# A change to a kernel

A Trainium2 kernel in Tile for eight cores. Each change is traced through the code before it is run; then its result is given, and at the end why.

## The inputs

From the reference program:

~~~python
D_MODEL = 1024
BATCH = 1
SEQ = 512
DEPTH = 2
GRID_W = 64
CTX_LEN = 256
HEAD_DIM = 64
N_Q_HEADS = 8
N_KV_HEADS = 2
GQA_GROUP = N_Q_HEADS // N_KV_HEADS
Q_W = N_Q_HEADS * HEAD_DIM
KV_W = N_KV_HEADS * HEAD_DIM
F_GROUPS = 8
F_GROUP_DIM = 64
F_W = F_GROUPS * F_GROUP_DIM
HYB_IN = Q_W + 2 * KV_W + F_W
HYB_OUT = Q_W + F_W
ROPE_HALF = HEAD_DIM // 2
ROPE_THETA = 10000.0
Q_BLOCK = 128
CONV_DIM = D_MODEL
CONV_WIDTH = 31
FFN_DIM = 2816
FFN_CONV_WIDTH = 3
N_EVEN = (DEPTH + 1) // 2
N_ODD = DEPTH // 2
NORM_EPS = 1e-6
LN_EPS = 1e-5
kernel_name = "hybrid_fourier_gqa_conformer_dit"
_drawn_inputs = setup_float32
def setup_float32(seed: int = 0) -> dict:
    key = jax.random.key(0)
    ks = jax.random.split(key, 32)
    D = D_MODEL
    nrm = lambda k, shape, s: jax.random.normal(k, shape, jnp.float32) * s
    return {
        "x": nrm(ks[0], (BATCH, SEQ, D), 1.0),
        "c": nrm(ks[1], (BATCH, D), 1.0),
        "ctx": nrm(ks[2], (BATCH, CTX_LEN, D), 1.0),
        "c_ctx": nrm(ks[3], (D,), 1.0),
        "w_ada": nrm(ks[4], (DEPTH, D, 6 * D), D ** -0.5),
        "b_ada": nrm(ks[5], (DEPTH, 6 * D), 0.02),
        "g_mix": 1.0 + nrm(ks[6], (DEPTH, D), 0.02),
        "g_ffn": 1.0 + nrm(ks[7], (DEPTH, D), 0.02),
        "w_in_hyb": nrm(ks[8], (N_EVEN, D, HYB_IN), D ** -0.5),
        "q_gain": 1.0 + nrm(ks[9], (N_EVEN, HEAD_DIM), 0.02),
        "k_gain": 1.0 + nrm(ks[10], (N_EVEN, HEAD_DIM), 0.02),
        "w_out_hyb": nrm(ks[11], (N_EVEN, HYB_OUT, D), HYB_OUT ** -0.5),
        "w_pw1": nrm(ks[12], (N_ODD, D, 2 * CONV_DIM), D ** -0.5),
        "b_pw1": nrm(ks[13], (N_ODD, 2 * CONV_DIM), 0.02),
        "w_cdw": nrm(ks[14], (N_ODD, CONV_WIDTH, CONV_DIM), CONV_WIDTH ** -0.5),
        "b_cdw": nrm(ks[15], (N_ODD, CONV_DIM), 0.02),
        "ln_g": 1.0 + nrm(ks[16], (N_ODD, CONV_DIM), 0.02),
        "ln_b": nrm(ks[17], (N_ODD, CONV_DIM), 0.02),
        "w_pw2": nrm(ks[18], (N_ODD, CONV_DIM, D), CONV_DIM ** -0.5),
        "b_pw2": nrm(ks[19], (N_ODD, D), 0.02),
        "w_up": nrm(ks[20], (DEPTH, D, 2 * FFN_DIM), D ** -0.5),
        "w_fdw": nrm(ks[21], (DEPTH, FFN_CONV_WIDTH, 2 * FFN_DIM), FFN_CONV_WIDTH ** -0.5),
        "b_fdw": nrm(ks[22], (DEPTH, 2 * FFN_DIM), 0.02),
        "w_down": nrm(ks[23], (DEPTH, FFN_DIM, D), FFN_DIM ** -0.5),
    }
def setup_float32(seed=0):
    import zlib
    import numpy as np
    out = dict(_drawn_inputs(seed))
    spreads = {}
    factors = {'ctx': 3.195,
     'g_mix': 5.769,
     'g_ffn': 2.938,
     'q_gain': 8.0,
     'k_gain': 8.0,
     'b_pw1': 25.416,
     'b_cdw': 24.659,
     'ln_g': 43.594,
     'ln_b': 45.8,
     'b_pw2': 28.682,
     'b_fdw': 3.673}
    for name, (base, spread) in spreads.items():
        noise = np.random.default_rng([zlib.crc32(name.encode()), seed]).standard_normal(out[name].shape)
        drawn = base * np.exp(spread * noise) if base else spread * noise
        out[name] = __import__('jax').numpy.asarray(drawn.astype(out[name].dtype))
    for name, factor in factors.items():
        out[name] = (out[name] * factor).astype(out[name].dtype)
    return out
def setup_inputs():
    return {k: jnp.asarray(v).astype(jnp.bfloat16) for k, v in setup_float32(0).items()}
~~~

## The kernel

This version passes the check below. Parts that the changes do not touch are left out, as marked.

~~~python
import contextlib
import math
import numpy as np
import ml_dtypes
from concourse import mybir, bass
F32 = mybir.dt.float32
F32R = mybir.dt.float32r
BF = mybir.dt.bfloat16
ACT = mybir.ActivationFunctionType
ALU = mybir.AluOpType
AX = mybir.AxisListType
ENG = mybir.EngineType
G = [list(range(8))]
CN = [(0, 1), (1, 3), (3, 5), (5, 8)]
CR = [(0, 2), (2, 4), (4, 6), (6, 7), (7, 8)]
def input_shard_spec():
    return {}
def _rope_tables():
    inv = 1.0 / (10000.0 ** (np.arange(0, 32, 2, dtype=np.float32) / 32))
    inv = np.concatenate([inv, inv])
    row = inv[:, None] * np.arange(8, dtype=np.float32)[None]
    col = inv[:, None] * np.arange(64, dtype=np.float32)[None]
    t = np.concatenate([np.tile(row, (4, 1)), np.tile(col, (4, 1))], 1)
    return np.concatenate([np.cos(t), np.sin(t)], 1).astype(np.float32)
def _rot_t():
    r = np.zeros((128, 128), np.float32)
    for h in range(4):
        b = 32 * h
        for m in range(16):
            r[b + m, b + m + 16] = -1.0
            r[b + 16 + m, b + m] = 1.0
    return np.ascontiguousarray(r.T)
def kernel(tc, ins, outs):
# ... lines 34 to 45 left out
    i2 = np.tile(np.eye(32), (4, 2))
    bfc = nc.inline_tensor(np.concatenate([np.eye(128), np.concatenate([c64, c64], 0), bo, i2, _rot_t()], 1).astype(ml_dtypes.bfloat16), name="bfc")
    def gate_on(inst, on):
        tc.add_manual_dep(inst.ins, on.ins.name, mybir.DependencyInfo(mybir.DependencyClass.Sync, mybir.DependencyReason.DATA), reason="gate")
        return inst
    with contextlib.ExitStack() as stack:
# ... lines 52 to 55 left out
        def T(shape, dt, name, tag=None):
            return pool.tile(shape, dt, name=name, tag=tag or name)
        def TA(shape, dt, name, tag=None):
            return pool_a.tile(shape, dt, name=name, tag=tag or name)
# ... lines 60 to 65 left out
        ident = cst[:, 0:128]
# ... lines 67 to 108 left out
        def warm(n, dst):
            for _ in range(n):
                pe.matmul(dst[:], lhsT=onesb[:], rhs=wrm[:], start=True, stop=True)
        meanb = T([128, 128], BF, "meanb")
        v.memset(meanb[:], 1.0 / 1024)
        m1s = TA([128, 6], F32, "m1s")
        v.memset(m1s[:], 0.0)
        onesr = T([64, 64], F32R, "onesr")
        v.tensor_copy(out=onesr[:], in_=onesb[0:64, 0:64])
        stc = TA([128, 8, 2], F32R, "stc")
        idr = TA([128, 128], F32R, "idr")
        v.tensor_copy(out=idr[:], in_=ident)
        bor = TA([128, 128], F32R, "bor")
        v.tensor_copy(out=bor[:], in_=cst[:, 256:384])
        xt = TA([128, 8, 768], F32R, "xt")
        qk = TA([64, 512], F32R, "qk")
        kf = TA([64, 768], F32R, "kf")
        vt = TA([128, 6, 64], BF, "vt")
        cat = TA([128, 512], BF, "cat")
        vat = T([128, 128], F32, "vat")
        vbt = T([128, 96], F32, "vbt")
        vct = T([128, 2, 16], F32, "vct")
        vcq = T([128, 2, 8], F32, "vcq")
# ... lines 132 to 139 left out
        def load_up(i, T, halves):
            if len(wup) <= i:
                wup.append(T([128, 8, 704], BF, f"wu{i}"))
            uv = ins["w_up"][i].rearrange("(k p) f -> p k f", p=128)
            return [nc.sync.dma_start(out=wup[i][:, :, h * 352:h * 352 + 352], in_=uv[:, :, bass.ds(pid * 352 + h * 2816, 352)]) for h in halves]
        def load_down(i, T, on=None):
            wd = T([128, 3, 1024], BF, f"wd{i}")
            first = nc.sync.dma_start(out=wd[:, 0:2], in_=ins["w_down"][i, bass.ds(pid * 352, 256), :].rearrange("(k p) f -> p k f", p=128))
            if on:
                gate_on(first, on)
            nc.sync.dma_start(out=wd[0:96, 2], in_=ins["w_down"][i, bass.ds(pid * 352 + 256, 96), :])
            wdn.append(wd)
        def ada2(blocks, pa2, defer=False):
            nb = len(blocks)
            for i, b in enumerate(blocks):
                for k in range(8):
                    pe.matmul(pa2[:, i, :], lhsT=wa2[:, k, b * 128:b * 128 + 128], rhs=ch[:, k, 0:2], start=(k == 0), stop=(k == 7))
            def send():
                ms = T([128, nb], F32, f"m2s{nb}")
                v.tensor_reduce(out=ms[:], in_=pa2[:, 0:nb, :], axis=AX.X, op=ALU.add)
                m2 = T([128, 8, nb], F32, f"m2{nb}")
                with tc.collective(replica_groups=G, shared_outs=[m2[:]], sems=1, stream="c") as cc:
                    (recv,) = cc.sems
                    inc = cc.remote_dma_broadcast_einops(m2[:], ms[:], remote_sem=recv, repeat="R p f -> S p R f")
                    cc.wait_inc(recv, inc, acquire=[m2[:]])
                return m2
            return send if defer else send()
        with tc.psum_pool(name="psA", bufs=1) as pp:
            def P(tag, shape, dt=F32, bufs=1):
                return pp.tile(shape, dt, name=tag, tag=tag, bufs=bufs)
            def PG(name):
                return pp.tile([128, 512], F32, name=name, tag="g", bufs=2)
            def PW(name):
                return pp.tile([128, 1024], F32, name=name, tag="w", bufs=2)
            xps = {}
            def xevac(t, eng):
                if eng is v:
                    v.tensor_copy(out=xt[:, :, t * 128:(t + 1) * 128], in_=xps[t][:])
                elif eng is s:
                    s.activation(xt[:, :, t * 128:(t + 1) * 128], xps[t][:], ACT.Copy)
            def xpose(t, eng):
                tp = xps[t] = P("tp", [128, 8, 128], BF, 2)
                for k in range(8):
                    pe.transpose(tp[:, k, :], xn[:, t, k * 128:(k + 1) * 128], ident)
                xevac(t, eng)
            wps = PW("warm")[:, 0:512]
# ... lines 186 to 189 left out
            s.activation(cs[:], pva[:, 0:16], ACT.Exp, scale=-1.0)
            v.tensor_scalar(out=cs[:], in0=cs[:], scalar1=1.0, scalar2=None, op0=ALU.add)
            v.reciprocal(out=cs[:], in_=cs[:])
            v.tensor_tensor(out=cs[:], in0=cs[:], in1=pva[:, 0:16], op=ALU.mult)
            chv = ch[:].rearrange("p k (a b) -> p a k b", b=2)
            csv = cs[:].rearrange("p (a k) -> p a k", a=2)
            v.tensor_copy(out=chv[:, :, :, 0], in_=csv)
            v.tensor_tensor(out=chv[:, :, :, 1], in0=csv, in1=chv[:, :, :, 0], op=ALU.subtract)
            v.tensor_copy(out=vat[:, 0:32], in_=pva[:, 0:32])
            warm(2, wps)
# ... lines 200 to 218 left out
            with tc.collective(replica_groups=G, shared_outs=[m1[:]], sems=1) as cc:
                (recv,) = cc.sems
                inc = cc.remote_dma_broadcast_einops(m1[:], m1s[:], remote_sem=recv, repeat="R p f -> S p R f")
                cc.wait_inc(recv, inc, acquire=[m1[:]])
            m1_sent = cc.last_trigger
            gate_on(nc.sync.dma_start(out=xn[:, 4:6], in_=ins["ctx"][0].rearrange("(t p) d -> p t d", p=128)), ada)
# ... lines 225 to 328 left out
            pss = pp.tile([128, 512], F32, name="pss", tag="tp", bufs=2)
# ... lines 330 to 352 left out
            def vf(ks):
                for k in ks:
                    pe.matmul(pvf[:], lhsT=wvf[:, k, :], rhs=xt[:, k, 0:512], start=(k == 0), stop=False)
# ... lines 356 to 363 left out
            def scores(t):
                sp = sps[t] = PW("S")
                pe.matmul(sp[:, 0:512], lhsT=qk[:, t * 128:(t + 1) * 128], rhs=kf[:, 0:512], start=True, stop=True)
                pe.matmul(sp[:, 512:768], lhsT=qk[:, t * 128:(t + 1) * 128], rhs=kf[:, 512:768], start=True, stop=True)
            def rowmax(t):
                st = sts[t] = pool_a.tile([128, 4], F32, name="st", tag="st", bufs=4)
                v.reduce_max(out=st[:, 0:1], in_=sps[t][:, 0:768], axis=AX.X, negate=True)
            def expo(t):
                p = ps[t] = pool_a.tile([128, 768], BF, name="p", tag="p", bufs=4)
                s.activation(p[:], sps[t][:, 0:768], ACT.Exp, bias=sts[t][:, 0:1], accum_out=sts[t][:, 2:3])
            def norm(t):
                st = sts[t]
                v.reciprocal(out=st[:, 3:4], in_=st[:, 2:3])
                v.tensor_scalar(out=ps[t][:], in0=ps[t][:], scalar1=st[:, 3:4], scalar2=None, op0=ALU.mult)
            def ptrans(t):
                tp = tps[t] = P("tp", [128, 6, 128], BF, 2)
                for k in range(6):
                    pe.transpose(tp[:, k, :], ps[t][:, k * 128:(k + 1) * 128], ident)
            def pevac(t, eng):
                ptt = ptts[t] = pool_a.tile([128, 6, 128], BF, name="ptt", tag="ptt", bufs=3)
                if eng is v:
                    v.tensor_copy(out=ptt[:], in_=tps[t][:])
                else:
                    s.activation(ptt[:], tps[t][:], ACT.Copy)
            def values(t, po):
                for k in range(6):
                    pe.matmul(po[0:64, t * 128:(t + 1) * 128], lhsT=vt[:, k, :], rhs=ptts[t][:, k, :], start=(k == 0), stop=(k == 5))
            def fourier(tts):
                for tt in tts:
                    for w in range(2):
                        for h in range(2):
                            pe.matmul(py[64 * h:64 * h + 64, 0:256], lhsT=fu[:, tt, 64 * w:64 * w + 64], rhs=fc[:, tt, 512 * w + 256 * h:512 * w + 256 * h + 256], start=(tt == 0 and w == 0), stop=(tt == 3 and w == 1))
# ... lines 396 to 416 left out
            pvt = pp.tile([128, 8, 128], BF, name="pvt", tag="g", bufs=2)
# ... lines 418 to 453 left out
        with tc.collective(replica_groups=G, shared_outs=[catr[:]], sems=1, stream="b") as cc:
            (recv,) = cc.sems
            inc = cc.remote_dma_broadcast_einops(catr[:], cat[:].rearrange("p (s t) -> p s t", t=64), remote_sem=recv, rearrange="R p S f -> S p R f")
            cc.wait_inc(recv, inc, acquire=[catr[:]])
        m2 = m2()
        with tc.psum_pool(name="psC", bufs=1) as pp:
            def P(tag, shape, dt=F32, bufs=1):
                return pp.tile(shape, dt, name=tag, tag=tag, bufs=bufs)
            def MM(name):
                return pp.tile([128, 512], F32, name=name, tag="mm", bufs=7)
            stack_a.close()
            pool_l = stack.enter_context(tc.sbuf_pool(name="sbl", bufs=1, reuse_waits="tile"))
            def TL(shape, dt, name, tag=None, bufs=None):
                if bufs:
                    return pool_l.tile(shape, dt, name=name, tag=tag or name, bufs=bufs)
                return pool_l.tile(shape, dt, name=name, tag=tag or name)
            pwv = [MM("pwo") for _ in range(5)]
            pwd = lambda t, d: t[d // 2 if d < 7 else 4][:, (d % 2) * 64:(d % 2) * 64 + 64]
            for d in range(8):
                for r in range(8):
                    mm = pe.matmul(pwd(pwv, d), lhsT=wo[:, r, d * 128:(d + 1) * 128], rhs=catr[:, r, :], start=(r == 0), stop=(r == 7))
                    if d == 0 and r == 0:
                        got_cat = mm
                if d == 3:
                    pvs = P("mm", [128, 1024], BF, 7)
                    pe.transpose(pvs[:, 0:96], vs[:], cst[0:96, 0:96])
                    s.activation(vat[:, 32:128], pvs[:, 0:96], ACT.Copy)
            load_down(0, T, got_cat)
            mod0 = T([128, 8, 4], F32, "mod0")
            v.tensor_tensor(out=mod0[:], in0=m2[:], in1=vbt[:, 16:48].rearrange("p (r b) -> p r b", b=4), op=ALU.add)
            m0 = mod0[:].rearrange("p r b -> p (r b)")
            gate = {("mix", 0): m0[:, 0:8], ("ffn", 0): m0[:, 24:32]}
            amods = T([128, 3, 8], F32, "amods")
            bmods = [m0[:, 8:16], None, None]
            def residual(dst, src, gt, add, pn, then=None):
                sqx = TL([128, 8, 64], BF, "sqx")
                wps = MM("warm")
                for c in range(4):
                    for d in (2 * c, 2 * c + 1):
                        if gt is not None:
                            v.scalar_tensor_tensor(out=dst[:, d, :], in0=pwd(src, d), scalar=gt[:, d:d + 1], in1=add[:, d, :], op0=ALU.mult, op1=ALU.add)
                        elif c == 3:
                            v.tensor_tensor(out=dst[:, d, :], in0=pwd(src, d), in1=add[:, d, :], op=ALU.add)
                    if gt is None and c < 3:
                        v.tensor_tensor(out=dst[:, 2 * c:2 * c + 2].rearrange("p d t -> p (d t)"), in0=src[c][:, 0:128], in1=add[:, 2 * c:2 * c + 2].rearrange("p d t -> p (d t)"), op=ALU.add)
                    if c == 3 and then:
                        then()
                    s.activation(sqx[:, 2 * c:2 * c + 2], dst[:, 2 * c:2 * c + 2], ACT.Square)
                    for d in (2 * c, 2 * c + 1):
                        pe.matmul(pn[:], lhsT=onesb[:], rhs=sqx[:, d, :], start=(d == 0), stop=(d == 7))
                    if c < 2:
                        warm(1, wps)
            def norm_send(x, idx, pn, table="silu_and_others", nwarm=10):
                rs = TL([128, 64], F32, "rs")
                s.activation(rs[:], pn[:], ACT.Ln, bias=epst[:, 0:1], scale=1.0 / 1024)
                s.activation(rs[:], rs[:], ACT.Exp, scale=-0.5)
                s.preload_act_table_set(table)
                xa = TL([128, 8, 64], F32, "xa")
                v.tensor_tensor(out=xa[:], in0=x[:], in1=amods[:, idx].unsqueeze(2).to_broadcast([128, 8, 64]), op=ALU.mult)
                hss, hgs = [], []
                for c, (b, e) in enumerate(CN):
                    h1 = TL([128, e - b, 64], F32, f"h1{c}")
                    v.tensor_tensor(out=h1[:], in0=xa[:, b:e], in1=rs[:].unsqueeze(1).to_broadcast([128, e - b, 64]), op=ALU.mult)
                    hs = TL([128, e - b, 64], BF, f"hs{c}")
                    v.tensor_tensor(out=hs[:], in0=h1[:], in1=bmods[idx][:, b:e].unsqueeze(2).to_broadcast([128, e - b, 64]), op=ALU.add)
                    hss.append(hs)
                    hgs.append(TL([128, 8, (e - b) * 64], BF, f"hg{idx}_{c}", f"hg{c}"))
                wps = MM("warm")
                warm(nwarm, wps)
                with tc.collective(replica_groups=G, shared_outs=[h[:] for h in hgs], sems=4) as cc:
                    incs = [cc.remote_dma_broadcast_einops(hgs[c][:], hss[c][:].rearrange("p k t -> p (k t)"), remote_sem=cc.sems[c], repeat="R p f -> S p R f") for c in range(4)]
                    for c in range(4):
                        cc.wait_inc(cc.sems[c], incs[c], acquire=[hgs[c][:]])
                return [hgs[c][:, :, (k - b) * 64:(k - b) * 64 + 64] for c, (b, e) in enumerate(CN) for k in range(b, e)]
            def ffn(i, hv, mid=None, filler=None, extra_outs=[], tail=None):
                wu, wd = wup[i], wdn[i]
                wid = [128, 128, 96]
                act = TL([128, 3, 512], BF, f"act{i}", "ffnact")
                first = None
                wuh = wu[:].rearrange("p k (h f) -> p k h f", h=2)
                def taps(c1, pu, n_, w0, w2):
                    v.scalar_tensor_tensor(out=c1[:, 1:n_], in0=pu[:, 0:n_ - 1], scalar=w0, in1=c1[:, 1:n_], op0=ALU.mult, op1=ALU.add)
                    v.scalar_tensor_tensor(out=c1[:, 0:n_ - 1], in0=pu[:, 1:n_], scalar=w2, in1=c1[:, 0:n_ - 1], op0=ALU.mult, op1=ALU.add)
                col = lambda j, c: vct[:, j, c:c + 1]
                qc = lambda q, c: vcq[:, q, c:c + 1]
                def up_pair(j, by_piece):
                    pus = [MM("pu"), MM("pu")]
                    order = [(h, k) for b, e in CN for h in range(2) for k in range(b, e)] if by_piece else [(h, k) for h in range(2) for k in range(8)]
                    mms = [pe.matmul(pus[h][:], lhsT=wu[:, k, h * 352 + j * 128:h * 352 + j * 128 + 128], rhs=hv[k], start=(k == 0), stop=(k == 7)) for h, k in order]
                    return pus, mms[0]
                def gate_pair(j, pus, eng):
                    cc_ = []
                    for h in range(2):
                        c1 = TL([128, 512], F32, "c1", bufs=4)
                        s.activation(c1[:], pus[h][:], ACT.Identity, scale=col(j, h * 8 + i * 3 + 1), bias=col(j, h * 8 + 6 + i))
                        taps(c1[:], pus[h][:], 512, col(j, h * 8 + i * 3), col(j, h * 8 + i * 3 + 2))
                        cc_.append(c1)
                    sa = TL([128, 512], F32, "sa", bufs=2)
                    s.activation(sa[:], cc_[0][:], ACT.Silu)
                    eng.tensor_tensor(out=act[:, j, :], in0=sa[:], in1=cc_[1][:], op=ALU.mult)
                pus, first = up_pair(0, True)
                if mid:
                    mid(first)
                gate_pair(0, pus, g)
                pu5, pu6 = MM("pu"), MM("pu")
                for k in range(8):
                    for h in range(2):
                        pe.matmul(pu5[64 * h:64 * h + 64, :], lhsT=wuh[:, k, h, 256:320], rhs=hv[k], start=(k == 0), stop=(k == 7))
                for k in range(8):
                    for q in range(2):
                        for h in range(2):
                            pe.matmul(pu6[64 * q + 32 * h:64 * q + 32 * h + 32, 0:320], lhsT=wuh[:, k, h, 320:352], rhs=hv[k][:, 3 * q:3 * q + 5, :], start=(k == 0), stop=(k == 7))
                sa = TL([128, 512], F32, "sa", bufs=2)
                bb = TL([96, 512], F32, "bb")
# ... lines 568 to 578 left out
                g.tensor_tensor(out=act[0:96, 2, :], in0=sa[0:96, :], in1=bb[:], op=ALU.mult)
                pus, _ = up_pair(1, False)
                gate_pair(1, pus, v)
                if i == 0:
                    s.preload_act_table_set("natural_log_exp_and_others")
                pds = {}
                def down(d, js):
                    if d not in pds:
                        pds[d] = MM("pd")
                    for j in js:
                        w = wid[j]
                        pe.matmul(pds[d][:], lhsT=wd[0:w, j, d * 128:(d + 1) * 128], rhs=act[0:w, j, :], start=(j == 0), stop=(j == 1))
                for j in (0, 2):
                    for d in range(5):
                        down(d, (j,))
                snds = [TL([128, 8, e - b, 64], BF, f"snd{c}") for c, (b, e) in enumerate(CR)]
                rcvs = [TL([128, 8, (e - b) * 64], BF, f"rcv{i}_{c}", f"rcv{c}") for c, (b, e) in enumerate(CR)]
                where = {d: (c, d - b) for c, (b, e) in enumerate(CR) for d in range(b, e)}
                if filler:
                    filler()
                with tc.collective(replica_groups=G, shared_outs=[r[:] for r in rcvs] + extra_outs, sems=len(CR) * (2 if tail else 1), stream="b") as cc:
                    incs = []
                    def send(c):
                        incs.append(cc.remote_dma_broadcast_einops(rcvs[c][:], snds[c][:].rearrange("p s d t -> p s (d t)"), remote_sem=cc.sems[c], rearrange="R p S f -> S p R f"))
                    def recv(c):
                        cc.wait_inc(cc.sems[c], incs[c], acquire=[rcvs[c][:]])
                    pf = {}
                    for d in range(8):
                        if d == 7 and tail:
                            for c in range(3):
                                send(c)
                            recv(0)
                            pf[0] = tail[0](0, rcvs)
                        down(d, (1,) if d < 5 else (0, 2, 1))
                        gc = gate[("ffn", i)][:, d:d + 1]
                        o, pi = snds[where[d][0]][:, :, where[d][1], :], pds[d][:].rearrange("p (s t) -> p s t", t=64)
                        if d % 2 == 0:
                            v.tensor_scalar(out=o, in0=pi, scalar1=gc, scalar2=None, op0=ALU.mult)
                        else:
                            s.activation(o, pi, ACT.Copy, scale=gc)
                    for c in range(len(incs), len(CR)):
                        if c == len(CR) - 1 and tail:
                            tail[1](cc, 0, pf[0])
                        send(c)
                    for c in range(len(pf), len(CR)):
                        recv(c)
                    if tail:
                        for c in range(1, len(CR)):
                            tail[1](cc, c, tail[0](c, rcvs))
                        tail[2](cc)
                return rcvs
            x1 = TL([128, 8, 64], F32, "x1")
            pn = P("sm", [128, 64])
            residual(x1, pwv, gate[("mix", 0)], xc, pn, lambda: v.scalar_tensor_tensor(out=amods[:, 0], in0=m0[:, 16:24], scalar=1.0, in1=vat[:, 32:40], op0=ALU.add, op1=ALU.mult))
            pvc = P("mm", [128, 8, 128], BF, 7)
            for j in range(2):
# ... lines 635 to 637 left out
            for q in range(4):
                pe.transpose(pvc[32 * q:32 * q + 32, 3, 0:16], vc[:, 320:352], cst[0:16, 0:16])
            hv = norm_send(x1, 0, pn, nwarm=7)
            v.tensor_copy(out=vct[:], in_=pvc[:, 0:2, 0:16])
            for q in range(2):
# ... lines 643 to 650 left out
            nid = TL([128, 128], F32R, "nid")
            g.tensor_scalar(out=nid[:], in0=cst[:, 0:128], scalar1=-1.0, scalar2=None, op0=ALU.mult)
            u4 = TL([128, 4, 544], BF, "u4")
            g.memset(u4[:], 0.0)
            v.tensor_tensor(out=dg[:].rearrange("p h j c -> p (h j) c"), in0=vat[:, 77:109].unsqueeze(2).to_broadcast([128, 32, 32]), in1=i2t.unsqueeze(1).to_broadcast([128, 32, 32]), op=ALU.mult)
            def mid0(first):
                gate_on(nc.sync.dma_start(out=wa2[:, :, 512:1280], in_=ins["w_ada"][1, :, bass.ds(pid * 768, 768)].rearrange("(k p) f -> p k f", p=128)), first)
                pv1 = ins["w_pw1"][0].rearrange("(k p) f -> p k f", p=128)
                nc.sync.dma_start(out=wp1[:, :, 0:128], in_=pv1[:, :, bass.ds(pid * 128, 128)])
                nc.sync.dma_start(out=wp1[:, :, 128:256], in_=pv1[:, :, bass.ds(pid * 128 + 1024, 128)])
                nc.sync.dma_start(out=wp2[:], in_=ins["w_pw2"][0].rearrange("(k p) f -> p k f", p=128))
            m2b = []
            def mid02():
                m2b.append(ada2([4, 5, 6, 7, 8, 9], P("sm", [128, 10, 2])))
            rcvs = ffn(0, hv, mid=mid0, filler=mid02)
            mod1 = T([128, 8, 6], F32, "mod1")
            v.tensor_tensor(out=mod1[:], in0=m2b[0][:], in1=vbt[:, 48:96].rearrange("p (r b) -> p r b", b=6), op=ALU.add)
            m1f = mod1[:].rearrange("p r b -> p (r b)")
            gate[("mix", 1)] = m1f[:, 16:24]
            gate[("ffn", 1)] = m1f[:, 40:48]
            v.scalar_tensor_tensor(out=amods[:, 1], in0=m1f[:, 8:16], scalar=1.0, in1=vat[:, 24:32], op0=ALU.add, op1=ALU.mult)
            v.scalar_tensor_tensor(out=amods[:, 2], in0=m1f[:, 32:40], scalar=1.0, in1=vat[:, 40:48], op0=ALU.add, op1=ALU.mult)
            bmods[1], bmods[2] = m1f[:, 0:8], m1f[:, 24:32]
            gb = TL([128, 8], F32, "gb")
            v.tensor_tensor(out=gb[:], in0=gate[("mix", 1)], in1=vat[:, 64:72], op=ALU.mult)
            pgrs = []
            gbc = TL([128, 8, 128], BF, "gbc")
            g.tensor_copy(out=gbc[:], in_=gate[("mix", 1)].unsqueeze(2).to_broadcast([128, 8, 128]))
            x2 = TL([128, 8, 64], F32, "x2")
            pn = P("sm", [128, 64])
            sqx = TL([128, 8, 64], BF, "sqx")
            def sumsq(c):
                for d in range(*CR[c]):
                    pe.matmul(pn[:], lhsT=onesb[:], rhs=sqx[:, d, :], start=(d == 0), stop=(d == 7))
            for c, (b, e) in enumerate(CR):
                pr = MM("pr")
                n_ = (e - b) * 64
                for r in range(8):
                    pe.matmul(pr[:, 0:n_], lhsT=ident, rhs=rcvs[c][:, r, :], start=(r == 0), stop=(r == 7))
                v.tensor_tensor(out=x2[:, b:e], in0=pr[:, 0:n_].rearrange("p (d t) -> p d t", t=64), in1=x1[:, b:e], op=ALU.add)
                s.activation(sqx[:, b:e], x2[:, b:e], ACT.Square)
                if c > 1:
                    sumsq(c - 2)
            sumsq(len(CR) - 2)
            sumsq(len(CR) - 1)
            grow = TL([128, 1024], BF, "grow")
            for h in range(2):
                pgr = MM("pgr")
                for d in range(4):
                    pe.matmul(pgr[:, d * 128:(d + 1) * 128], lhsT=gbc[:, 4 * h + d, :], rhs=ident, start=True, stop=True)
                pgrs.append(pgr)
            hv = norm_send(x2, 1, pn, table="sigmoid_and_others", nwarm=8)
            xb = TL([128, 8, 64], F32, "xb")
            v.tensor_tensor(out=xb[:], in0=x2[:], in1=gb[:].unsqueeze(2).to_broadcast([128, 8, 64]), op=ALU.add)
            for h in range(2):
                s.activation(grow[:, 512 * h:512 * h + 512], pgrs[h][:], ACT.Copy)
            def fold(eng, rs_):
                for r in rs_:
                    eng.tensor_tensor(out=wp2[:, r, :], in0=wp2[:, r, :], in1=grow[:], op=ALU.mult)
            fold(g, (6, 7))
            fold(v, (0, 1, 2, 3))
            HV = [(0, 5), (5, 8)]
            pas, pgs = [MM("pa") for _ in HV], [MM("pg") for _ in HV]
            first = None
            for b, e in CN:
                for q, (r0, r1) in enumerate(HV):
                    for o, pt in ((128, pgs[q]), (0, pas[q])):
                        for k in range(b, e):
                            mm = pe.matmul(pt[:, 0:(r1 - r0) * 64], lhsT=wp1[:, k, o:o + 128], rhs=hv[k][:, r0:r1, :], start=(k == 0), stop=(k == 7))
                            first = first or mm
            gate_on(load_up(1, TL, (0, 1))[0], first)
            load_down(1, TL)
            wps = MM("warm")
            warm(1, wps)
            tg = TL([128, 512], F32, "tg")
            SP4 = [(12, 332), (332, 527)]
            sel = []
            for q, (r0, r1) in enumerate(HV):
                b, e = r0 * 64, r1 * 64
                s.activation(tg[:, b:e], pgs[q][:, 0:e - b], ACT.Sigmoid, bias=vat[:, 73:74])
                v.scalar_tensor_tensor(out=upd[:, 15 + b:15 + e], in0=pas[q][:, 0:e - b], scalar=vat[:, 72:73], in1=tg[:, b:e], op0=ALU.add, op1=ALU.mult)
            cv = TL([128, 512], BF, "cv")
            for q in range(2):
# ... lines 734 to 753 left out
            with tc.collective(replica_groups=G, shared_outs=[cvr[:]], sems=1, stream="b") as cc:
                (recv,) = cc.sems
                inc = cc.remote_dma_broadcast_einops(cvr[:], cv[:].rearrange("p (s t) -> p s t", t=64), remote_sem=recv, rearrange="R p S f -> S p R f")
                cc.wait_inc(recv, inc, acquire=[cvr[:]])
            sql = TL([128, 8, 64], BF, "sql")
            pl = MM("pl")
# ... lines 760 to 762 left out
            for h in range(2):
                if h == 0:
                    s.activation(sql[:, 0:4], cvr[:, 0:4], ACT.Square)
                else:
                    v.tensor_tensor(out=sql[:, 4:8], in0=cvr[:, 4:8], in1=cvr[:, 4:8], op=ALU.mult)
                for r in range(4 * h, 4 * h + 4):
                    pe.matmul(pl2[:, 0:64], lhsT=meanb[:], rhs=sql[:, r, :], start=(r == 0), stop=False)
            mu = TL([128, 64], F32, "mu")
            mu2 = TL([128, 64], F32R, "mu2")
            s.activation(mu2[:], pl[:, 0:64], ACT.Square)
            s.activation(mu[:], pl[:, 0:64], ACT.Copy)
            pe.matmul(pl2[:, 0:64], lhsT=nid[:], rhs=mu2[:], start=False, stop=True)
            xl = TL([128, 8, 64], F32, "xl")
            wide = lambda t: t.unsqueeze(1).to_broadcast([128, 4, 64])
            tall = lambda a, h: vat[:, a + 4 * h:a + 4 * h + 4].unsqueeze(2).to_broadcast([128, 4, 64])
            half = lambda t, h: t[:, 4 * h:4 * h + 4]
            var = TL([128, 64], F32, "var")
            v.tensor_scalar(out=var[:], in0=pl2[:, 0:64], scalar1=0.0, scalar2=None, op0=ALU.max)
            v.tensor_tensor(out=half(xl, 0), in0=half(cvr, 0), in1=wide(mu[:]), op=ALU.subtract)
            v.tensor_tensor(out=half(xl, 1), in0=half(cvr, 1), in1=wide(mu[:]), op=ALU.subtract)
            g.tensor_tensor(out=half(xl, 1), in0=half(xl, 1), in1=tall(48, 1), op=ALU.mult)
            v.tensor_tensor(out=half(xl, 0), in0=half(xl, 0), in1=tall(48, 0), op=ALU.mult)
            s.activation(var[:], var[:], ACT.Ln, bias=epst[:, 1:2])
            s.activation(var[:], var[:], ACT.Exp, scale=-0.5)
            s.preload_act_table_set("silu_and_others")
            for h in range(2):
                v.tensor_tensor(out=half(xl, h), in0=half(xl, h), in1=wide(var[:]), op=ALU.mult)
                v.tensor_tensor(out=half(xl, h), in0=half(xl, h), in1=tall(56, h), op=ALU.add)
            ls = TL([128, 8, 64], BF, "ls")
            wps = MM("warm")
            warm(8, wps)
            pww = [MM("pw") for _ in range(5)]
            for b, e in ((0, 2), (2, 4), (4, 8)):
                s.activation(ls[:, b:e], xl[:, b:e], ACT.Silu)
                for d in range(8):
                    for r in range(b, e):
                        pe.matmul(pwd(pww, d), lhsT=wp2[:, r, d * 128:(d + 1) * 128], rhs=ls[:, r, :], start=(r == 0 and (d % 2 == 0 or d == 7)), stop=(r == 7 and (d % 2 == 1 or d == 6)))
            s.preload_act_table_set("natural_log_exp_and_others")
            x3 = TL([128, 8, 64], F32, "x3")
            pn = P("sm", [128, 64])
            residual(x3, pww, None, xb, pn)
            hv = norm_send(x3, 2, pn)
            x3h = TL([128, 2, 8, 64], BF, "x3h")
            v.tensor_copy(out=x3h[:, 0], in_=x3[:])
            v.tensor_tensor(out=x3h[:, 1], in0=x3[:], in1=x3h[:, 0], op=ALU.subtract)
            x3t = TL([64, 1024], F32, "x3t")
            def x3_tokens():
                for hf in range(2):
                    px = MM("px")
                    for dd in range(4):
                        for e in range(2):
                            pe.matmul(px[0:64, dd * 128:(dd + 1) * 128], lhsT=x3h[:, e, hf * 4 + dd, :], rhs=ident, start=(e == 0), stop=(e == 1))
                    s.activation(x3t[:, hf * 512:(hf + 1) * 512], px[0:64, :], ACT.Copy)
            ogs = [TL([64, 8, 256], BF, f"og{c}") for c in range(4)]
            dsts = [ogs[b // 2][:, :, (b % 2) * 128:(b % 2) * 128 + (e - b) * 128] for b, e in CR]
            def final_sum(c, rcvs):
                b, e = CR[c]
                pf = MM("pf")
                for r in range(8):
                    for dd in range(e - b):
                        pe.matmul(pf[dd * 64:dd * 64 + 64, 0:128], lhsT=rcvs[c][:, r, dd * 64:(dd + 1) * 64], rhs=ident, start=(r == 0), stop=(r == 7))
                return pf
            og_incs = []
            def final_send(cc, c, pf):
                b, e = CR[c]
                ot = TL([64, (e - b) * 128], BF, f"ot{c}")
                for dd in range(e - b):
                    v.tensor_tensor(out=ot[:, dd * 128:dd * 128 + 128], in0=pf[dd * 64:dd * 64 + 64, 0:128], in1=x3t[:, (b + dd) * 128:(b + dd + 1) * 128], op=ALU.add)
                og_incs.append(cc.remote_dma_broadcast_einops(dsts[c], ot[:], remote_sem=cc.sems[len(CR) + c], repeat="R p f -> S p R f"))
            def final_recv(cc):
                for c in range(len(CR)):
                    cc.wait_inc(cc.sems[len(CR) + c], og_incs[c], acquire=[dsts[c]])
            ffn(1, hv, filler=x3_tokens, extra_outs=dsts, tail=(final_sum, final_send, final_recv))
            ov = outs[0][0].rearrange("(r p) d -> p r d", p=64)
            for c in range(4):
                (nc.sync if c % 2 == 0 else nc.scalar).dma_start(out=ov[:, :, c * 256:(c + 1) * 256], in_=ogs[c][:])
~~~

## The check

Each version is built for the chip and then run in the instruction-level simulator with its race detector on. The run must end, and the outputs must be finite and agree with the reference within bounds. A version can fail by a data race, a semaphore race, a deadlock, NaN or inf, wrong values, a read of memory that it has not written, or a refusal by the build. The simulator fills memory that was never written with NaN and refuses most reads of bytes that still belong to an earlier tile. Tile gives a tile its slot at its first write; tiles of one tag take their slots in the order in which the code first writes them, while other ready work may be reordered; a deadlock over slots is found when the kernel is built.

## Change 1, to the kernel above

~~~diff
--- before.py
+++ after.py
@@ -116,7 +116,7 @@
         onesr = T([64, 64], F32R, "onesr")
         v.tensor_copy(out=onesr[:], in_=onesb[0:64, 0:64])
         stc = TA([128, 8, 2], F32R, "stc")
-        idr = TA([128, 128], F32R, "idr")
+        idr = T([128, 128], F32R, "idr")
         v.tensor_copy(out=idr[:], in_=ident)
         bor = TA([128, 128], F32R, "bor")
         v.tensor_copy(out=bor[:], in_=cst[:, 256:384])
@@ -149,11 +149,13 @@
                 gate_on(first, on)
             nc.sync.dma_start(out=wd[0:96, 2], in_=ins["w_down"][i, bass.ds(pid * 352 + 256, 96), :])
             wdn.append(wd)
-        def ada2(blocks, pa2, defer=False):
-            nb = len(blocks)
+        def ada2m(blocks, pa2):
             for i, b in enumerate(blocks):
                 for k in range(8):
                     pe.matmul(pa2[:, i, :], lhsT=wa2[:, k, b * 128:b * 128 + 128], rhs=ch[:, k, 0:2], start=(k == 0), stop=(k == 7))
+        def ada2(blocks, pa2, defer=False):
+            nb = len(blocks)
+            ada2m(blocks, pa2)
             def send():
                 ms = T([128, nb], F32, f"m2s{nb}")
                 v.tensor_reduce(out=ms[:], in_=pa2[:, 0:nb, :], axis=AX.X, op=ALU.add)
@@ -503,7 +505,7 @@
                         pe.matmul(pn[:], lhsT=onesb[:], rhs=sqx[:, d, :], start=(d == 0), stop=(d == 7))
                     if c < 2:
                         warm(1, wps)
-            def norm_send(x, idx, pn, table="silu_and_others", nwarm=10):
+            def norm_send(x, idx, pn, table="silu_and_others", nwarm=10, fill=None):
                 rs = TL([128, 64], F32, "rs")
                 s.activation(rs[:], pn[:], ACT.Ln, bias=epst[:, 0:1], scale=1.0 / 1024)
                 s.activation(rs[:], rs[:], ACT.Exp, scale=-0.5)
@@ -518,6 +520,8 @@
                     v.tensor_tensor(out=hs[:], in0=h1[:], in1=bmods[idx][:, b:e].unsqueeze(2).to_broadcast([128, e - b, 64]), op=ALU.add)
                     hss.append(hs)
                     hgs.append(TL([128, 8, (e - b) * 64], BF, f"hg{idx}_{c}", f"hg{c}"))
+                if fill:
+                    fill()
                 wps = MM("warm")
                 warm(nwarm, wps)
                 with tc.collective(replica_groups=G, shared_outs=[h[:] for h in hgs], sems=4) as cc:
@@ -525,7 +529,7 @@
                     for c in range(4):
                         cc.wait_inc(cc.sems[c], incs[c], acquire=[hgs[c][:]])
                 return [hgs[c][:, :, (k - b) * 64:(k - b) * 64 + 64] for c, (b, e) in enumerate(CN) for k in range(b, e)]
-            def ffn(i, hv, mid=None, filler=None, extra_outs=[], tail=None):
+            def ffn(i, hv, mid=None, late=None, extra_outs=[], tail=None):
                 wu, wd = wup[i], wdn[i]
                 wid = [128, 128, 96]
                 act = TL([128, 3, 512], BF, f"act{i}", "ffnact")
@@ -584,46 +588,40 @@
                 pds = {}
                 def down(d, js):
                     if d not in pds:
-                        pds[d] = MM("pd")
+                        pds[d] = P("sm", [128, 512]) if d == 5 else MM("pd")
                     for j in js:
                         w = wid[j]
                         pe.matmul(pds[d][:], lhsT=wd[0:w, j, d * 128:(d + 1) * 128], rhs=act[0:w, j, :], start=(j == 0), stop=(j == 1))
                 for j in (0, 2):
                     for d in range(5):
                         down(d, (j,))
+                for d in (5, 6):
+                    down(d, (0, 2))
                 snds = [TL([128, 8, e - b, 64], BF, f"snd{c}") for c, (b, e) in enumerate(CR)]
                 rcvs = [TL([128, 8, (e - b) * 64], BF, f"rcv{i}_{c}", f"rcv{c}") for c, (b, e) in enumerate(CR)]
                 where = {d: (c, d - b) for c, (b, e) in enumerate(CR) for d in range(b, e)}
-                if filler:
-                    filler()
-                with tc.collective(replica_groups=G, shared_outs=[r[:] for r in rcvs] + extra_outs, sems=len(CR) * (2 if tail else 1), stream="b") as cc:
+                with tc.collective(replica_groups=G, shared_outs=[r[:] for r in rcvs] + extra_outs, sems=len(CR) * (2 if tail else 1) + (1 if late else 0), stream="b") as cc:
                     incs = []
                     def send(c):
                         incs.append(cc.remote_dma_broadcast_einops(rcvs[c][:], snds[c][:].rearrange("p s d t -> p s (d t)"), remote_sem=cc.sems[c], rearrange="R p S f -> S p R f"))
                     def recv(c):
                         cc.wait_inc(cc.sems[c], incs[c], acquire=[rcvs[c][:]])
-                    pf = {}
                     for d in range(8):
-                        if d == 7 and tail:
-                            for c in range(3):
-                                send(c)
-                            recv(0)
-                            pf[0] = tail[0](0, rcvs)
-                        down(d, (1,) if d < 5 else (0, 2, 1))
+                        down(d, (1,) if d < 7 else (0, 2, 1))
                         gc = gate[("ffn", i)][:, d:d + 1]
                         o, pi = snds[where[d][0]][:, :, where[d][1], :], pds[d][:].rearrange("p (s t) -> p s t", t=64)
                         if d % 2 == 0:
                             v.tensor_scalar(out=o, in0=pi, scalar1=gc, scalar2=None, op0=ALU.mult)
                         else:
                             s.activation(o, pi, ACT.Copy, scale=gc)
-                    for c in range(len(incs), len(CR)):
-                        if c == len(CR) - 1 and tail:
-                            tail[1](cc, 0, pf[0])
+                    for c in range(len(CR)):
                         send(c)
-                    for c in range(len(pf), len(CR)):
+                    if late:
+                        late(cc, cc.sems[-1])
+                    for c in range(len(CR)):
                         recv(c)
                     if tail:
-                        for c in range(1, len(CR)):
+                        for c in range(len(CR)):
                             tail[1](cc, c, tail[0](c, rcvs))
                         tail[2](cc)
                 return rcvs
@@ -659,23 +657,17 @@
                 nc.sync.dma_start(out=wp1[:, :, 0:128], in_=pv1[:, :, bass.ds(pid * 128, 128)])
                 nc.sync.dma_start(out=wp1[:, :, 128:256], in_=pv1[:, :, bass.ds(pid * 128 + 1024, 128)])
                 nc.sync.dma_start(out=wp2[:], in_=ins["w_pw2"][0].rearrange("(k p) f -> p k f", p=128))
-            m2b = []
-            def mid02():
-                m2b.append(ada2([4, 5, 6, 7, 8, 9], P("sm", [128, 10, 2])))
-            rcvs = ffn(0, hv, mid=mid0, filler=mid02)
-            mod1 = T([128, 8, 6], F32, "mod1")
-            v.tensor_tensor(out=mod1[:], in0=m2b[0][:], in1=vbt[:, 48:96].rearrange("p (r b) -> p r b", b=6), op=ALU.add)
-            m1f = mod1[:].rearrange("p r b -> p (r b)")
-            gate[("mix", 1)] = m1f[:, 16:24]
-            gate[("ffn", 1)] = m1f[:, 40:48]
-            v.scalar_tensor_tensor(out=amods[:, 1], in0=m1f[:, 8:16], scalar=1.0, in1=vat[:, 24:32], op0=ALU.add, op1=ALU.mult)
-            v.scalar_tensor_tensor(out=amods[:, 2], in0=m1f[:, 32:40], scalar=1.0, in1=vat[:, 40:48], op0=ALU.add, op1=ALU.mult)
-            bmods[1], bmods[2] = m1f[:, 0:8], m1f[:, 24:32]
-            gb = TL([128, 8], F32, "gb")
-            v.tensor_tensor(out=gb[:], in0=gate[("mix", 1)], in1=vat[:, 64:72], op=ALU.mult)
+            m2b = T([128, 8, 6], F32, "m2b")
+            def mid02(cc, sem):
+                pa2 = MM("pa2")
+                ada2m([4, 5, 6, 7, 8, 9], pa2[:, 0:12].rearrange("p (a b) -> p a b", b=2))
+                ms = TL([128, 6], F32, "m2s6")
+                v.tensor_reduce(out=ms[:], in_=pa2[:, 0:12].rearrange("p (a b) -> p a b", b=2), axis=AX.X, op=ALU.add)
+                inc = cc.remote_dma_broadcast_einops(m2b[:], ms[:], remote_sem=sem, repeat="R p f -> S p R f")
+                cc.wait_inc(sem, inc, acquire=[m2b[:]])
+            rcvs = ffn(0, hv, mid=mid0, late=mid02, extra_outs=[m2b[:]])
             pgrs = []
             gbc = TL([128, 8, 128], BF, "gbc")
-            g.tensor_copy(out=gbc[:], in_=gate[("mix", 1)].unsqueeze(2).to_broadcast([128, 8, 128]))
             x2 = TL([128, 8, 64], F32, "x2")
             pn = P("sm", [128, 64])
             sqx = TL([128, 8, 64], BF, "sqx")
@@ -693,6 +685,17 @@
                     sumsq(c - 2)
             sumsq(len(CR) - 2)
             sumsq(len(CR) - 1)
+            mod1 = T([128, 8, 6], F32, "mod1")
+            v.tensor_tensor(out=mod1[:], in0=m2b[:], in1=vbt[:, 48:96].rearrange("p (r b) -> p r b", b=6), op=ALU.add)
+            m1f = mod1[:].rearrange("p r b -> p (r b)")
+            gate[("mix", 1)] = m1f[:, 16:24]
+            gate[("ffn", 1)] = m1f[:, 40:48]
+            v.scalar_tensor_tensor(out=amods[:, 1], in0=m1f[:, 8:16], scalar=1.0, in1=vat[:, 24:32], op0=ALU.add, op1=ALU.mult)
+            v.scalar_tensor_tensor(out=amods[:, 2], in0=m1f[:, 32:40], scalar=1.0, in1=vat[:, 40:48], op0=ALU.add, op1=ALU.mult)
+            bmods[1], bmods[2] = m1f[:, 0:8], m1f[:, 24:32]
+            gb = TL([128, 8], F32, "gb")
+            v.tensor_tensor(out=gb[:], in0=gate[("mix", 1)], in1=vat[:, 64:72], op=ALU.mult)
+            g.tensor_copy(out=gbc[:], in_=gate[("mix", 1)].unsqueeze(2).to_broadcast([128, 8, 128]))
             grow = TL([128, 1024], BF, "grow")
             for h in range(2):
                 pgr = MM("pgr")
@@ -798,21 +801,20 @@
                     for r in range(b, e):
                         pe.matmul(pwd(pww, d), lhsT=wp2[:, r, d * 128:(d + 1) * 128], rhs=ls[:, r, :], start=(r == 0 and (d % 2 == 0 or d == 7)), stop=(r == 7 and (d % 2 == 1 or d == 6)))
             s.preload_act_table_set("natural_log_exp_and_others")
-            x3 = TL([128, 8, 64], F32, "x3")
+            x3 = TL([128, 8, 64], F32R, "x3")
             pn = P("sm", [128, 64])
             residual(x3, pww, None, xb, pn)
-            hv = norm_send(x3, 2, pn)
-            x3h = TL([128, 2, 8, 64], BF, "x3h")
-            v.tensor_copy(out=x3h[:, 0], in_=x3[:])
-            v.tensor_tensor(out=x3h[:, 1], in0=x3[:], in1=x3h[:, 0], op=ALU.subtract)
-            x3t = TL([64, 1024], F32, "x3t")
+            pxs = []
             def x3_tokens():
                 for hf in range(2):
                     px = MM("px")
                     for dd in range(4):
-                        for e in range(2):
-                            pe.matmul(px[0:64, dd * 128:(dd + 1) * 128], lhsT=x3h[:, e, hf * 4 + dd, :], rhs=ident, start=(e == 0), stop=(e == 1))
-                    s.activation(x3t[:, hf * 512:(hf + 1) * 512], px[0:64, :], ACT.Copy)
+                        pe.matmul(px[0:64, dd * 128:(dd + 1) * 128], lhsT=x3[:, hf * 4 + dd, :], rhs=idr[:], start=True, stop=True)
+                    pxs.append(px)
+            hv = norm_send(x3, 2, pn, nwarm=4, fill=x3_tokens)
+            x3t = TL([64, 1024], F32, "x3t")
+            for hf in range(2):
+                s.activation(x3t[:, hf * 512:(hf + 1) * 512], pxs[hf][0:64, :], ACT.Copy)
             ogs = [TL([64, 8, 256], BF, f"og{c}") for c in range(4)]
             dsts = [ogs[b // 2][:, :, (b % 2) * 128:(b % 2) * 128 + (e - b) * 128] for b, e in CR]
             def final_sum(c, rcvs):
@@ -832,7 +834,7 @@
             def final_recv(cc):
                 for c in range(len(CR)):
                     cc.wait_inc(cc.sems[len(CR) + c], og_incs[c], acquire=[dsts[c]])
-            ffn(1, hv, filler=x3_tokens, extra_outs=dsts, tail=(final_sum, final_send, final_recv))
+            ffn(1, hv, extra_outs=dsts, tail=(final_sum, final_send, final_recv))
             ov = outs[0][0].rearrange("(r p) d -> p r d", p=64)
             for c in range(4):
                 (nc.sync if c % 2 == 0 else nc.scalar).dma_start(out=ov[:, :, c * 256:(c + 1) * 256], in_=ogs[c][:])
~~~

### Trace

1. The hunks, in order.
 - `idr` moves from `TA` to `T` (128×128 F32R, 512 bytes a partition).
 - `ada2` is split: its matmuls become `ada2m`, and its send keeps the old path.
 - `norm_send` gains `fill`, called before its `warm` tile.
 - In `ffn`, `filler` becomes `late`. `pd5` moves to tag "sm", `pd5` and `pd6` get their j=0,2 matmuls early, one semaphore is added for `late`, and the tail's early send/receive is removed.
 - `m2b` becomes a [128,8,6] F32 tile written by the `ffn(0)` collective. `mid02` uses an "mm" bank `pa2` and a `TL` tile "m2s6".
 - `mod1`, `gate`, `amods`, `bmods`, `gb` and the `gbc` copy move after the x2 loop.
 - `x3` becomes F32R, `x3h` goes, and `x3_tokens` uses `idr` inside `norm_send`. The copies into `x3t` follow it.

2. Is `idr` alive when x3 is transposed? `stack_a.close()` comes before `TL`, so a `TA` tile would have been gone. The new line is `idr = T(...)`, written by `v.tensor_copy(out=idr[:], in_=ident)` at the start. No printed line writes it again. In the first phase the 512 bytes only change pool. In the last phase `pool` gains 512 and `pool_l` loses `x3h`, 2·8·64·2 = 2048 bytes, and gains 24 for "m2s6". The old `m26` tile, 192 bytes, is replaced by `m2b`, 192 bytes. The space does not grow.

3. PSUM capacity of psC: seven "mm" banks and one "sm" bank. `P("sm", [128, 512])` in F32 is 2048 bytes, exactly one bank, so the sum stays 8 banks.

4. Can "sm" lock up? First writes in order: x1's `pn`, `pd5` of ffn 0, x2's `pn`, `pd5` of ffn 1, with x3's `pn` before that last one. x1's `pn` is last read by the `Ln` activation in `norm_send`, which precedes the collective that feeds ffn 0. `pd5` is read by `s.activation(o, pi, ACT.Copy, scale=gc)`, since d=5 is odd. x2's `pn` is first written by `sumsq(0)`, which runs after `pr` for c=2 and needs `rcvs`, sent from the evacuated `pd` tiles. The old `P("sm", [128, 10, 2])` user is gone. No later holder is needed to free an earlier one.

5. Can "mm" lock up in `ffn`? First writes: `pus(0)` two, `pu5`, `pu6`, `pus(1)` two, `pd0`..`pd4`, `pd6`, `pd7`, in ffn 0 `pa2`, and in ffn 1 the `pf` tiles. With `pd0`..`pd4` holding five slots, `pus(1)` holds the other two. `pd6` therefore waits for one to be freed by `gate_pair(1, pus, v)`. That is ScalarE `Identity` plus VectorE taps on matmuls already issued; nothing there reads a `pd`. Then `pd7` takes the seventh slot: 0,1,2,3,4,6,7. `pa2` needs `pd0` evacuated by the VectorE scale at d=0, which needs only act column block 1. This closes without a cycle.

6. Are the split accumulations right? For d=5, `down(5, (0, 2))` issues start at j=0, then j=2; later `down(5, (1,))` issues stop. For d=7 the order is 0,2,1 in one go. Each group owns its bank, so no other `first_mm` clears its bits, which is the zero-region condition on the Trainium skill's PSUM page. Act rows for j=2 are written by `g.tensor_tensor(out=act[0:96, 2, :]...)` before these reads, and `wid[2]`=96 matches them. The lines left out of ffn fill `sa` and `bb` and are unchanged.

7. `pa2`: `pa2[:, 0:12]` viewed as (a=6, b=2). `ada2m` runs i=0..5 with b=4..9, so weight columns 512:640 first, 768:896 at i=2, and 1152:1280 last; `mid0` loads `wa2[:, :, 512:1280]`. Six groups share one bank, but each finishes its eight k before the next start, and a clear touches bits only. `tensor_reduce` over X gives [128,6], matching `ms`.

8. Semaphores. ffn 0 asks for 5+1 = 6; sends use 0..4, `late` uses `cc.sems[-1]`, index 5, with one broadcast and one `wait_inc` of its own `inc`. ffn 1 has `late=None`, so 10: receives 0..4 and final 5..9, as `cc.sems[len(CR) + c]` expects. Could every core wait before sending? In ffn 0 all five sends and the m2 send precede any wait. In ffn 1 all five sends come first, then receives, then each `tail[1]` send, and `final_recv` last. No wait precedes the matching send on the peers.

9. Is `m2b` open to remote writing? It is in `shared_outs` through `extra_outs=[m2b[:]]`, received by `acquire=[m2b[:]]`, and read only by the moved `mod1` add. Its tag is its own, so there is no earlier tile to clobber.

10. Does anything read the moved values too early? In the x2 loop only `rcvs`, `x1`, `ident`, `sqx` and `pn` are used. `gbc` is allocated before and written before the `pgr` matmuls. `amods[:, 1]` and `bmods[1]` precede `norm_send(x2, 1, ...)`; `gb` precedes `xb`. `gate[("ffn", 0)]`, used in ffn 0, was set from `mod0`. The order holds.

11. x3 as F32R. Writers are the VectorE adds in `residual` (c=0..2 on pairs, c=3 per d). Readers are the `Square` activation, the `xa` multiply and the new matmul. In the matmul, `lhsT=x3[:, d, :]` is [128,64] and `rhs=idr[:]` [128,128], both F32R, out `px[0:64, ...]` F32, 64 rows by 128 columns: shapes fit. Could precision break the check? Any F32R rounding reaches the residual once before a bf16 output. The Trainium skill does not say how coarse F32R is; an F32R matmul also already feeds the variance through `nid` and `mu2`. This leaves a small doubt only.

12. px slots. Five `pww`, the residual's `warm`, `px0`, then `px1` as the eighth, which waits for a `pww` slot freed by residual's adds; these depend on nothing later. The following `warm` waits likewise on another `pww` or the old `warm`. Both px are freed by the two `ACT.Copy` into `x3t`, which need only px. Each hf is four one-matmul groups, dd=0..3, filling columns 0..511, and hf=1 uses d=4..7. `x3t` is complete before `final_send` reads it.

13. `final_sum` now runs c=0..4 after every receive. Each `pf` needs one mm slot, freed by `final_send`'s add in the same trip, and all `pd` tiles are evacuated before the sends.

14. No step leads to a failure. The riskiest new access is the `pd5` reuse of the single "sm" bank, closed by the `Ln` read of `pn` before it and by `s.activation(o, pi, ACT.Copy, scale=gc)` after it. The residual doubts are the F32R operands in the builder and the precision. The forecast is a pass.

Verdict before the run: it passes the check (chance of passing: 84 in 100).

### Result

The version passed the check.

## Why change 1 passed

A near version deadlocked:

~~~text
concourse.bass_interp.DeadlockException: Deadlock detected!
Core 0, ins I-681, BassTilePoolBoundary (release boundary of pool sba) from kernel.py::466 deadlocked waiting for instruction I-1602, InstMatmult from kernel.py::812 to complete in instruction I-681
Core 0, ins I-681, BassTilePoolBoundary (release boundary of pool sba) from kernel.py::466 deadlocked waiting for instruction I-1603, InstMatmult from kernel.py::812 to complete in instruction I-681
Core 0, ins I-681, BassTilePoolBoundary (release boundary of pool sba) from concourse/kerne
~~~

From that version to this one:

~~~diff
--- before.py
+++ after.py
@@ -117,5 +117,5 @@
         v.tensor_copy(out=onesr[:], in_=onesb[0:64, 0:64])
         stc = TA([128, 8, 2], F32R, "stc")
-        idr = TA([128, 128], F32R, "idr")
+        idr = T([128, 128], F32R, "idr")
         v.tensor_copy(out=idr[:], in_=ident)
         bor = TA([128, 128], F32R, "bor")
~~~

The place most likely to break was `idr`. Change 1 gives it a late reader: `lhsT=x3[:, hf * 4 + dd, :], rhs=idr[:]`, long after `stack_a.close()`.

The line that keeps it right is `idr = T([128, 128], F32R, "idr")`. It places `idr` in `pool`, which `stack_a.close()` does not end: `T` tiles such as `m2` and `mod0` are used past it.

The near version differs only there, with `TA`. Its message has the release boundary of pool sba, from `kernel.py::466`, waiting for the matmuls I-1602 and I-1603 from `kernel.py::812`. Counted from the hunk headers, these are `stack_a.close()` and the `px` matmul. Those matmuls also read `x3`, a `TL` tile; `pool_l` is opened after the close, with `reuse_waits="tile"`. The boundary waits for the readers of `idr`; likely some tiles of `pool_l` wait for those readers too, and the readers wait, through `x3` and all that leads to it, for such tiles. The message prints only the first half.

The deciding rule comes from the message: a pool's release boundary waits for the readers of its tiles, later ones included.

The remaining risks close in the code. `pd5` holds the single "sm" bank between two `pn` tiles in `ffn(0)`, and after the last `pn` in `ffn(1)`, and is freed by its `s.activation(o, pi, ACT.Copy, scale=gc)`. `late` sends on its own `cc.sems[-1]`.

The trace in hindsight. Step 2 decided it: it saw the late reader of `idr` and the move from `TA` to `T`.

One statement there is false: "a `TA` tile would have been gone". The near run shows the boundary waiting for the late matmuls, which is a deadlock, not a freed tile. Its space sum also leaves out the 24 bytes that `pool` loses with the old "m2s6" tile; its conclusion holds. Step 10's "only" is too narrow: the x2 loop also uses `onesb` and `x2`, which the change does not move. Step 14 called the `pd5` reuse the riskiest new access; the near run broke at the late read of `idr` instead.

The recounted numbers hold: 512 bytes for `idr`, 2048 for `x3h`, 192 for `m2b`, seven "mm" slots and one "sm" bank, 6 and 10 semaphores, `wa2` columns 512:640 to 1152:1280.

Step 6 rested partly on left-out `ffn` lines. Step 11's doubt over F32R operands and precision is settled for this check by the pass. Nothing here was run on a chip.

To carry over. When a change gives an old tile a reader after the close of the pool that holds it, check whether that reader depends on tiles of a pool opened after the close on the closed pool's bytes; if it does, one cure is to move the tile, as here, to a pool that stays open. Otherwise the release boundary waits for the new reader, which can itself depend on tiles of the pool opened after it.
